# A change to a kernel

A Trainium2 kernel in raw Bass. Each change is traced through the code before it is run; then its result is given, and at the end why.

## The inputs

From the reference program:

~~~python
D_MODEL = 1024
BATCH = 1
SEQ = 512
DEPTH = 2
HEAD_DIM = 64
N_HEADS = D_MODEL // HEAD_DIM
D_FF = 4 * D_MODEL
DECAY_LORA = 64
AAA_LORA = 64
GATE_LORA = 160
N_SHIFT_MIX = 6
BLOCK_Q = 128
N_A_LAYERS = DEPTH // 2
N_B_LAYERS = DEPTH - N_A_LAYERS
NORM_EPS = 1e-6
GN_EPS = 64e-5
DEPTH_2 = 1
N_HEADS_2 = 8
N_KV = 2
GQA = N_HEADS_2 // N_KV
CMP_BLOCK = 32
CMP_STRIDE = 16
SLC_BLOCK = 64
N_SLC = 16
WINDOW = 512
Q_BLOCK = 128
SLC_Q_BLOCK = 64
FORCE_SCORE = 1e4
SCALE = 1.0 / math.sqrt(HEAD_DIM)
CONV_WIDTH = D_MODEL
CONV_K = 3
D_FF_2 = 4 * D_MODEL
EPS = 1e-6
NEG_INF = -1e30
QW = N_HEADS_2 * HEAD_DIM
KVW = N_KV * HEAD_DIM
SPLITS = (QW, KVW, KVW, KVW, KVW, KVW, KVW, 3 * N_HEADS_2,
          CONV_WIDTH, CONV_WIDTH, CONV_WIDTH, D_MODEL, D_MODEL)
PROJ_WIDTH = sum(SPLITS)
SPLIT_POINTS = tuple(int(v) for v in np.cumsum(SPLITS)[:-1])
_drawn_inputs = setup_inputs
def setup_inputs(seed=0):
    out = dict(first_inputs(seed))
    for name, value in second_inputs(seed + 1).items():
        if name != "x":
            out[name + "_2"] = value
    return out
def setup_inputs(seed=0):
    import zlib
    import numpy as np
    out = dict(_drawn_inputs(seed))
    spreads = {}
    factors = {'rwkv_w1': 8.0,
     'rwkv_w2': 8.0,
     'rwkv_a0': 3.702,
     'rwkv_a1': 3.836,
     'rwkv_a2': 3.842,
     'rwkv_k_k': 3.873,
     'rwkv_k_a': 2.891,
     'rwkv_lnx_w': 3.375,
     'rwkv_lnx_b': 8.0,
     'kv_norm_g': 3.979,
     'k_norm_g': 7.141,
     'attn_norm_g': 7.238,
     'q_norm_g': 7.419,
     'q_norm_g_2': 6.502,
     'k_norm_g_2': 7.362,
     'cmp_pos_k_2': 8.0,
     'cmp_pos_v_2': 2.741}
    for name, (base, spread) in spreads.items():
        noise = np.random.default_rng([zlib.crc32(name.encode()), seed]).standard_normal(out[name].shape)
        drawn = base * np.exp(spread * noise) if base else spread * noise
        out[name] = __import__('jax').numpy.asarray(drawn.astype(out[name].dtype))
    for name, factor in factors.items():
        out[name] = (out[name] * factor).astype(out[name].dtype)
    return out
~~~

## The kernel

This version passes the check below. Parts that the changes do not touch are left out, as marked.

~~~python
from contextlib import ExitStack
import numpy as np
import concourse.bass as bass
from concourse import mybir
F32 = mybir.dt.float32
F32R = mybir.dt.float32r
ALU = mybir.AluOpType
ACT = mybir.ActivationFunctionType
AX = mybir.AxisListType.X
BF16 = mybir.dt.bfloat16
P = 128
T = 512
D = 1024
DT = D // P
HD = 64
# ... lines 16 to 20 left out
TH = T // 2
# ... lines 22 to 27 left out
CMPB = 32
# ... lines 29 to 107 left out
def build(nc, xT, stream, vecs, consts, consts2, cmpw, out):
    def at(name, shape, off, dt=F32):
        return nc.alloc_sbuf_tensor_at(name, shape, dt, offset=off)
# ... lines 111 to 122 left out
    at_of = {"rstd": o + 192, "tmpA": o + 192 + 2048, "tmpB": o + 192 + 4096, "ssq": o + 192 + 6144}
    rstd = at("rstd", [P, T], o + 192)
    tmpA = at("tmpA", [P, T], o + 192 + 2048)
    tmpB = at("tmpB", [P, T], o + 192 + 4096)
    ssq = at("ssq", [P, T], o + 192 + 6144)
# ... lines 128 to 140 left out
    tmp = [tmpA, tmpB]
# ... lines 142 to 156 left out
    AG = at("AG", full, zone(3))
# ... lines 158 to 176 left out
    ST = ssq
    kkR = at("kkR", [P, T], at_of["ssq"], F32R)
    boR = at("boR", [P, T], at_of["tmpA"], F32R)
    gnR = at("gnR", [P, T], at_of["ssq"], F32R)
    idB = at("idB", [P, P], at_of["tmpB"], BF16)
    unB = at("unB", [P, C], at_of["tmpB"] + 256, BF16)
    knR = at("knR", [P, T], zone(9, 2048), F32R)
    qnR = at("qnR", [P, T], zone(9, 4096), F32R)
    qkR = at("qkR", [P, T], zone(6, 13440), F32R)
    sgH = at("sgH", [P, 2, T], zone(7), F32R)
    sgL = at("sgL", [P, 2, T], zone(7, 4096), F32R)
    G = at("G", full, zone(6))
    oH = at("oH", [P, 2, DT, P], zone(5), F32R)
    oL = at("oL", [P, 2, DT, P], zone(5, 8192), F32R)
    pH = at("pH", [P, 2, DT, P], zone(9), F32R)
    pL = at("pL", [P, 2, DT, P], zone(9, 8192), F32R)
    YH = at("YH", full, zone(1), F32R)
    YL = at("YL", full, zone(2), F32R)
    HH = at("HH", full, zone(4), F32R)
    HL = at("HL", full, zone(5), F32R)
    HQ = at("HQ", full, zone(6), F32R)
    LQ = at("LQ", full, zone(7), F32R)
    hidH = [at(f"hidH{b}", [P, 4, T], zone(6 + b), F32R) for b in range(2)]
    hidL = [at(f"hidL{b}", [P, 4, T], zone(6 + b, 8192), F32R) for b in range(2)]
    relT = at("relT", [P, 2, T], zone(8))
    sqrT = at("sqrT", [P, 2, T], zone(8, 4096))
    FH = at("FH", [P, 7, 4, P], zone(4), F32R)
    FL = at("FL", [P, 7, 4, P], zone(5), F32R)
    zT = [[relT[:, 0, :], relT[:, 1, :]], [at("relA", [P, T], zone(4, 14336))[:, :], at("relB", [P, T], zone(5, 14336))[:, :]]]
# ... lines 206 to 214 stand in the diff
    QR = at("QR", full, zone(8))
    krow = at("krow", [P, T], zone(9))
    qrow = at("qrow", [P, T], zone(9, 6144))
    OH = at("OH", full, zone(8), F32R)
    OL = at("OL", full, zone(0), F32R)
    CC = at("CC", full, zone(6))
    CU = at("CU", full, zone(7))
    ZH = at("ZH", full, zone(0), F32R)
    ZL = at("ZL", full, zone(1), F32R)
    SG = at("SG", full, zone(8))
    MX = at("MX", full, zone(9))
    R1 = at("R1", full, zone(0))
    R2 = at("R2", [P, 3, T], zone(1))
    GT = at("GT", [P, QT, 32], zone(1, 6144))
    V3 = at("V3", [P, 2, QT, P], zone(6))
    KC = at("KC", [P, CMPB], zone(6, 4096))
    VC = at("VC", [CMPB, P], zone(6, 4224))
    CE = at("CE", [P, 2, CMPB, CMPN], zone(6, 4736))
    KCA = at("KCA", [P, 2, CMPB], zone(6, 12928), F32R)
    KCB = at("KCB", [P, 2, CMPB], zone(6, 13184), F32R)
    K2A = at("K2A", [P, 2, 2, T], zone(6, 4736), F32R)
    K2B = at("K2B", [P, 2, 2, T], zone(1, 7168), F32R)
    CW = at("CW", [P, 2, 2048], zone(7))
    NHi = at("NHi", [P, 4, T], zone(0), F32R)
    NLo = [at(f"NLo{b}", [P, 2, T], zone(b, 8192 - 8192 * b), F32R) for b in range(2)]
# ... lines 240 to 243 left out
    qkrow = at("qkrow", [P, T], at_of["ssq"])
    KS = at("KS", [P, 2, CMPB], zone(6, 15488))
    def attention_buffers(tag, work, pairs, consts_at, masks_at):
        return dict(P=at("pr" + tag, [P, 4, T], zone(work)), PT=at("pt" + tag, [P, 4, QT, P], zone(work, 8192)),
                    QA=at("qa" + tag, [P, 2, 2, T], zone(pairs), F32R), QB=at("qb" + tag, [P, 2, 2, T], zone(pairs, 8192), F32R),
                    c2=at("c2" + tag, [P, NC2], consts_at), msk=at("mk" + tag, [P, NMASK], masks_at, BF16),
                    id=at("ib" + tag, [P, P], masks_at + 512, BF16), col=at("cl" + tag, [P, 4, 3, 2], masks_at + 768))
# ... lines 251 to 284 left out
    with ExitStack() as ctx:
# ... lines 286 to 300 left out
        for name, first, value in (("fa_k_hi", "z_new", 40), ("fa_k_b", "z", 40), ("fa_k_lo", "q_new", 52), ("fa_rc", "gram_read", 40),
# ... lines 302 to 305 left out
                                   ("prod", "mix_t", 24), ("chain", "mix_m", 24), ("snap", "mix_hi", 24), ("form_lo", "mix_lo", 24),
                                   ("form_hi", "lora_read", 16), ("form_sum", "rkv_read", 24), ("relu", "kn_rest", 8),
                                   ("x_scaled", "kk_spread", 8), ("x_sum", "bo_spread", 8), ("x_form_hi", "tok_done", 24), ("x_form_lo", "k_scaled", 8)):
# ... lines 309 to 317 left out
        def count(name, value):
            first, before = shared.get(name, (name, 0))
            return S(first), before + value
# ... lines 321 to 325 left out
        ps = ctx.enter_context(nc.psum_tensor("ps", [P, 8, T], F32))
# ... lines 327 to 335 left out
        def pair_number(m, i, r):
            return 12 * m + 4 * i + r
# ... lines 338 to 360 left out
        def _(sp):
# ... lines 362 to 374 left out
            def rest(first, n, i=None):
                for j in range(n):
                    b = first + j if i is None else i * RAW + j
                    sp.wait_ge(S("split_ready"), b - (RAW - 1))
                    src = stream[b] if i is None else stream[bass.ds(b, 1)].squeeze(0)
                    sp.dma_start(raw[:, j, :], src).then_inc(S(f"raw_in{j}"), 16)
# ... lines 381 to 393 left out
        def _(pool):
# ... lines 395 to 416 left out
            def lo_apart(b, j):
                hi, lo = APART[b]
                pool.tensor_tensor(lo, raw[:, j, :].rearrange("p (k m) -> p k m", k=DT), hi.bitcast(F32), ALU.subtract)\
                    .then_inc(S("split_ready"), 1)
            def split_lo(j, a, z, b=None):
                s = SLOT.get(b, j % SPL)
                return pool.tensor_tensor(wlo[:, s, a:z, :], raw[:, j, a * P:z * P].rearrange("p (k m) -> p k m", k=z - a),
                                          whi[:, s, a:z, :].bitcast(F32), ALU.subtract)
# ... lines 425 to 461 left out
            def form_lows(m, i, r):
                for p in range(7):
                    pool.wait_ge(*count("form_hi", 7 * pair_number(m, i, r) + p + 1))
                    low = pool.tensor_tensor(FL[:, p, :, :], form_source(m, r, p), FH[:, p, :, :].bitcast(F32), ALU.subtract)
# ... lines 466 to 490 left out
            def attend(tag, units, B, src, last_split, gate=None, keys=None, beside=None, first=None, new=None):
                per_pair = len([x for x in units if x[1] == 0])
                def stack(p, hp, normalised):
# ... lines 494 to 507 left out
                    pool.tensor_scalar(B["QA"][h, p % 2, hp, :], src(p)[h, :], 1.0, 0.0, ALU.mult, ALU.add).then_inc(count(f"{tag}_q_nat", 0)[0], 1)
# ... lines 509 to 589 left out
        UP_BANKS = [4, 6, 7, 0, 1]
        @block.tensor
        def _(pe):
            def three(acc, w, hi, lo, start, stop):
                s, k = w
                pe.matmul(acc, whi[:, s, k, :], hi, start=start, stop=False)
                pe.matmul(acc, whi[:, s, k, :], lo, start=False, stop=False)
                return pe.matmul(acc, wlo[:, s, k, :], hi, start=False, stop=stop)
            def norm_mean(n):
                pe.wait_ge(S("norm_sum"), DT * n + DT)
                pe.matmul(ps[:, 4, :], one.to_broadcast([P, P]), ssq[:, :], start=True, stop=True)\
                    .then_inc(S("norm_mean"), 1)
            def head_sums(tag, i, n, bank=5, src=lambda i: tmp[i % 2][:, :]):
                pe.wait_ge(*count(f"{tag}_sq", i + 2))
                for t in (i, i + 1):
                    pe.matmul(ps[64 * (t % 2):64 * (t % 2) + 64, bank, :], gather_heads(t), src(t),
# ... lines 606 to 621 left out
            def lora_up(first, end):
# ... lines 623 to 626 left out
                for t in range(first, end):
# ... lines 628 to 631 left out
                    acc = ps[:, UP_BANKS[t % len(UP_BANKS)], :]
                    pe.matmul(acc, upH[r, e, :], loH[r, :], start=True, stop=False)
                    pe.matmul(acc, upH[r, e, :], loL[r, :], start=False, stop=False)
                    mm = pe.matmul(acc, upL[r, e, :], loH[r, :], start=False, stop=True)
# ... lines 636 to 671 left out
            def tokens(u):
                src, ready = [(Kk, "kt"), (AG, "bt"), (Vv, "rkv_read")][u // 8]
# ... lines 674 to 689 left out
                for j in range(4):
                    mm = pe.transpose(ps[:, token_bank(u), j * P:(j + 1) * P], src[:, 4 * g + j, n * P:(n + 1) * P], ident)
# ... lines 692 to 745 left out
            def gram(bank, n, lhs, rhs, turned=False):
                for p in range(DT):
                    for hp in range(2):
                        for c in range(2):
                            mm = pe.matmul(square(bank + hp, 1 - c if turned else c, hp, p), lhs[half(hp), p, tokens_of(n, c)],
                                           rhs[half(hp), p, tokens_of(n, c)], start=p == 0, stop=True, skip_group_check=True)
# ... lines 752 to 763 left out
            def add_identity(bank):
                pe.matmul(ps[:, bank, :].rearrange("p (a b) -> p a b", a=DT), idB[:, :], unB[:, :].unsqueeze(1).to_broadcast([P, DT, C]),
                          start=False, stop=True, skip_group_check=True).then_inc(count("id_added", 0)[0], 1)
# ... lines 767 to 771 left out
            def level_update(hp, last=False):
                for p in range(DT):
                    for c in range(2):
                        if not last:
                            mt = pe.matmul(square(4 + hp, c, hp, p), mQ[half(1 - c), hp, p, :], mZ[half(1 - c), hp, p, :],
                                           start=False, stop=True, skip_group_check=True)
                        mq = pe.matmul(square(6 + hp, 1 - c, hp, p), mZ[half(1 - c), hp, p, :], mQ[half(1 - c), hp, p, :],
                                       start=False, stop=True, skip_group_check=True)
# ... lines 780 to 782 left out
            for n in range(QT):
# ... lines 784 to 823 left out
                for hp in range(2):
                    pe.wait_ge(S("gram_read"), 10 * n + 8 + hp)
                    for p in range(DT):
                        for c in range(2):
                            mm = pe.matmul(square(2 + hp, side(c, hp), hp, p), mK[half(c), hp, p, :], Vtok[half(c), n, head(hp, p)],
                                           start=p == 0, stop=False, skip_group_check=True)
                mm.then_inc(S("v_product"), 1)
                pe.wait_ge(S("gram_read"), 10 * n + 10)
                for p in range(DT):
                    for c in range(2):
                        for hp in range(2):
                            mm = pe.matmul(ps[half(hp), 4 + c, p * HD:(p + 1) * HD], Ktok[half(c), n, head(hp, p)], Vtok[half(c), n, head(hp, p)],
                                           start=p == 0, stop=False, skip_group_check=True)
                mm.then_inc(S("state_sum"), 1)
                for c in range(2):
# ... lines 839 to 843 left out
                    for p in range(DT):
                        for hp in range(2):
                            mm = pe.matmul(square(2 + hp, side(c, hp), hp, p), KN[half(hp), p, tc], ST[half(hp), p * HD:(p + 1) * HD],
                                           start=False, stop=True, skip_group_check=True)
# ... lines 848 to 851 left out
                    for hp in range(2):
                        mm = pe.matmul(ps[half(hp), 4 + c, :], ident[half(hp), half(hp)], ST[half(hp), :], start=False, stop=False, skip_group_check=True)
                    mm.then_inc(S("state_sum"), 1)
                    if c == 0:
                        pe.wait_ge(S("q_new"), 13 * n + 13)
                        for p in range(DT):
                            for m in range(2):
                                for hp in range(2):
                                    mm = pe.matmul(ps[half(hp), 6 + m, p * HD:(p + 1) * HD], Vtok[half(m), n, head(hp, p)], mRK[half(m), hp, p, :],
                                                   start=p == 0, stop=False, skip_group_check=True)
# ... lines 862 to 871 left out
                    for p in range(DT):
                        for hp in range(2):
                            mm = pe.matmul(ps[half(hp), 6 + c, p * HD:(p + 1) * HD], ST[half(hp), p * HD:(p + 1) * HD], Rr[half(hp), p, tc],
                                           start=False, stop=False, skip_group_check=True)
# ... lines 876 to 879 left out
                    for p in range(DT):
                        for hp in range(2):
                            mm = pe.matmul(ps[half(hp), 4 + c, p * HD:(p + 1) * HD], Btok[k, n, head(hp, p)], mT[k, hp, p, :],
                                           start=False, stop=True, skip_group_check=True)
# ... lines 884 to 887 left out
                    for p in range(DT):
                        for hp in range(2):
                            mm = pe.matmul(ps[half(hp), 6 + c, p * HD:(p + 1) * HD], mT[k, hp, p, :], mRB[k, hp, p, :],
                                           start=False, stop=True, skip_group_check=True)
# ... lines 892 to 948 left out
            def mlp(m, norm, hi, lo):
# ... lines 950 to 956 left out
                        return mm
                    for j in range(4):
                        ready(b + j)
                        if first:
                            pe.wait_ge(S("x_up"), DT * norm - 3 + j)
                        if free:
                            pe.wait_ge(S("rel"), 8 * m + g * 4 + j - 3)
                        if first and j == 0:
                            steps(0, 0, 6)
                            ready(b + 1)
                            pe.wait_ge(S("x_up"), DT * norm - 2)
                            steps(1, 0, 2)
                            steps(0, 6, DT).then_inc(S("blk"), 1)
                        else:
                            steps(j, 2 if first and j == 1 else 0, DT).then_inc(S("blk"), 1)
                        if first and j == 1:
                            norm_mean(norm)
                def pair_up(i, r):
                    Q, b = pair_number(m, i, r), pair_block(m, i, r)
                    if r == 0:
                        pe.wait_ge(S("rel"), 8 * m + 8)
                    for p, (bank, start) in enumerate([(0, True), (1, True), (2, True), (3, True), (0, False), (2, False), (3, False)]):
                        if r == 0:
                            pe.wait_ge(*count("x_form_lo", 7 * m + p + 1))
                        if p < 5:
# ... lines 982 to 994 stand in the diff
                        if j == 0:
                            pe.wait_ge(S("hid"), FT * m + g * 4 + 4)
                        free = None if first and j < 2 else ("down", DOWNS * m + g * 4 + j - 1)
                        if last and j >= 2:
                            free = ("x_up", DT * norm + 2 * j - 2)
                        wide_tiles(b + j, (base + j) % SPL, j, 0, (hidH[buf], lambda k: hidL[buf][:, k, :]), free)
                up(base, 0, first=True, free=False)
                up(base + 4, 1)
                down(base + 8, 0, 0, first=True)
                with pe.Fori(0, 3) as i:
                    pair_up(i, 0)
                    pair_up(i, 1)
                    down(base + 16 + i * 16, i * 2 + 1, 1)
                    pair_up(i, 2)
                    pair_up(i, 3)
                    down(base + 24 + i * 16, i * 2 + 2, 0)
                down(base + 60, 7, 1, last=True)
            pe.wait_ge(S("y_done"), NCH)
            for i in range(DT + 3):
                if i < DT:
                    if i >= 4:
                        pe.wait_ge(S("gn_c"), i - 3)
                    pe.matmul(ps[:, i % 4, :], const("bones"), Rr[:, i, :], start=True, stop=True).then_inc(S("gn_mean"), 1)
                if i >= 4 and i % 2 == 0:
                    head_sums("gn", i - 4, DT, 5, bonus_of)
            GATE_BANKS = [6, 7, 4, 0, 1, 2, 3, 6]
            g0, y0 = START["gate_up"], START["rwkv_o"]
            def gate_tile(e):
# ... lines 1023 to 1029 left out
                acc = ps[:, GATE_BANKS[e], :]
                mm = three(acc, (g0 % SPL, e), sgH[:, 0, :], sgL[:, 0, :], True, False)
                if e == 7:
                    mm.then_inc(S("blk"), 1)
                mm = three(acc, ((g0 + 1) % SPL, e), sgH[:, 1, :], sgL[:, 1, :], False, True)
                mm.then_inc(S("gate_up") if e < 7 else S("blk"), 1)
            def y_apart(e, k):
                acc = ps[:, e, :]
                wH, wL = APART[y0 + e]
                pe.matmul(acc, wH[:, k, :], YH[:, k, :], start=k == 0, stop=False)
                pe.matmul(acc, wH[:, k, :], YL[:, k, :], start=False, stop=False)
                mm = pe.matmul(acc, wL[:, k, :], YH[:, k, :], start=False, stop=k == DT - 1)
# ... lines 1042 to 1106 left out
            def attend(tag, units, B, keys_of, values_of, bias_rows, after, outs, beside=None, second=None):
# ... lines 1108 to 1110 left out
                def scores(u):
# ... lines 1112 to 1117 left out
                    for hp in range(2):
                        bank = 2 * (u % 2) + hp
                        acc = ps[:, bank, 0:n]
# ... lines 1121 to 1123 left out
                        pe.matmul(acc, B["QA"][:, p % 2, hp, q], ka[:, 0:n], start=True, stop=False)
                        pe.matmul(acc, B["QB"][rows, p % 2, hp, q], kb[rows, 0:n], start=False, stop=False)
                        if name == "cmp":
                            mm = pe.matmul(acc, B["id"][:, :], mask(B, "cneg", i), start=False, stop=True)
# ... lines 1128 to 1350 left out
        def _(act):
# ... lines 1352 to 1357 left out
            def mark(ins, name):
                first = shared.get(name, (name, 0))[0]
                ticks[first] = ticks.get(first, 0) + 1
                ins.then_inc(S(first), 1)
# ... lines 1362 to 1495 left out
            for n in range(QT):
# ... lines 1497 to 1510 left out
                for lv in range(5):
# ... lines 1512 to 1515 left out
                    for hp in range(2):
                        act.wait_ge(S("q"), 10 * n + 2 * lv + hp + 1)
                        if lv == 4 and hp:
                            for c in range(2):
                                to, of = slice(c * HD, c * HD + HD), slice(HD - c * HD, P - c * HD)
                                mark(act.activation(mQ[to, hp, :, :], heads_of(6 + hp, of), ACT.Copy), "q_new")
# ... lines 1522 to 1532 left out
            def head_squares(tag, n, src, after):
                for i in range(n):
# ... lines 1535 to 1537 left out
                    mark(act.activation(tmp[i % 2][:, :], src(i), ACT.Square), f"{tag}_sq")
# ... lines 1539 to 1541 left out
            def mlp(m, norm):
# ... lines 1543 to 1569 left out
                    weight_high(6)
                    squared(1, 0)
                    weight_high(7)
                    squared(1, 1)
                    square_high(1, 0)
                    x_form_high(0)
                    x_form_high(1)
                    weight_high(8)
                    squared(1, 2)
                    square_high(1, 1)
                    x_form_high(2)
                    x_form_high(3)
                    weight_high(9)
                    squared(1, 3)
                    square_high(1, 2)
                    x_form_high(4)
                    square_high(1, 3)
                    x_form_high(5)
                    x_form_high(6)
                    weight_high(10)
                    weight_high(11)
                def x_form_high(p):
                    n = (0, 1, 3, None, 2, 4, 5)[p]
                    if p in (0, 3):
                        act.wait_ge(*count("x_scaled", DT * m + DT))
# ... lines 1595 to 1602 stand in the diff
                        act.wait_ge(S("blk"), base + 8)
                    if p in SUMS_DONE:
                        act.wait_ge(*count("form_sum", 4 * Q + SUMS_DONE[p]))
                    if p < 5:
                        act.wait_ge(*count("prod", 5 * Q - 4 + p))
                    else:
                        act.wait_ge(S("blk"), b + p - 4 - (6 if r % 2 == 0 else 2))
                    act.activation(FH[:, p, :, :], form_source(m, r, p), ACT.Copy).then_inc(count("form_hi", 0)[0], 1)
# ... lines 1611 to 1633 stand in the diff
                def hidden_high(i, r, o):
                    g, j = 2 * i + 2 + r // 2, 2 * (r % 2) + o
                    act.wait_ge(S("full"), FT * m + g * 4 + j + 1)
                    act.activation(hidH[r // 2][:, j, :], sqrT[:, o, :], ACT.Copy).then_inc(S("hidhi"), 1)
                def turn_of_pairs(i, r):
                    n = r + 1
                    for p in range(7):
                        form_high(i, r, p)
# ... lines 1642 to 1661 stand in the diff
                    hidden_high(i, n, 1)
                first_group()
                second_group()
                with act.Fori(0, 3) as i:
                    turn_of_pairs(i, 0)
                    turn_of_pairs(i, 2)
            act.wait_ge(S("y_done"), NCH)
            act.sem_inc(S("rec_done"), 1)
            mark(act.activation(sgH[:, :, :], sgF[:, :, :], ACT.Copy), "sg_hi")
            for i in range(DT):
                act.wait_ge(S("gn_c"), i + 1)
                mark(act.activation(bon[:, i, :] if i < 6 else tmp[i - 6][:, :], Rr[:, i, :], ACT.Square), "gn_sq")
            head_root("gn", DT, 5, epsg)
            def gate_read(e):
                if e < 7:
                    act.wait_ge(S("gate_up"), e + 1)
                else:
                    act.wait_ge(S("blk"), START["gate_up"] + 2)
                mark(act.activation(G[:, e, :], ps[:, (6, 7, 4, 0, 1, 2, 3, 6)[e], :], ACT.Copy), "gn_aff")
            for e in range(6):
                gate_read(e)
            for i in range(DT):
                act.wait_ge(S("y_gated"), i + 1)
                mark(act.activation(YH[:, i, :], tmp[i % 2][:, :], ACT.Copy), "y_hi")
                if i == 0:
# ... lines 1687 to 1697 left out
            link(act.activation(ssq[0:16, :], ssq[0:16, :], ACT.Identity, bias=vcol("f_bias")[0:16, :]), "f_logit")
            link(act.activation(frow[0:16, :], ssq[0:16, :], ACT.Abs))
# ... lines 1700 to 1714 left out
            def attend(tag, units, B, src, dst, extras, outs, beside=None, stacked=False):
                per_pair = len([x for x in units if x[1] == 0])
                pairs = len(units) // per_pair
                def queries(p):
# ... lines 1719 to 1721 left out
                    for hp in range(2):
                        mark(act.activation(B["QA"][across(hp), p % 2, hp, :], src(p)[data(hp), :], ACT.Copy), f"{tag}_q_dup")
# ... lines 1724 to 1867 left out
        def _(dve):
# ... lines 1869 to 1874 left out
            def mark(ins, name):
                first = shared.get(name, (name, 0))[0]
                ticks[first] = ticks.get(first, 0) + 1
                ins.then_inc(S(first), 1)
            def norm_sum(n, i):
                dve.wait_ge(S("norm_sq"), DT * n + i + 1)
                if i == 0:
                    mark(dve.tensor_copy(ssq[:, :], tmp[0][:, :]), "norm_sum")
                else:
                    dve.wait_ge(S("norm_sum"), DT * n + i)
                    mark(dve.tensor_tensor(ssq[:, :], ssq[:, :], tmp[i % 2][:, :], ALU.add), "norm_sum")
# ... lines 1886 to 1910 left out
            def x_lo(i):
                dve.wait_ge(S("x_hi"), i + 1)
                mark(dve.scalar_tensor_tensor(XL[:, i, :], X[:, i, :], vcol("norm_g", i), XH[:, i, :].bitcast(F32), ALU.mult, ALU.subtract), "x_lo")
# ... lines 1914 to 1934 left out
            mark(dve.tensor_tensor(loL[:, :], loF[:, :], loH[:, :].bitcast(F32), ALU.subtract), "lo_split")
# ... lines 1936 to 1945 left out
            def mix_lo(n):
# ... lines 1947 to 1949 left out
                link(dve.tensor_tensor(lo, mixM[:, n % 2, :], hi.bitcast(F32), ALU.subtract), "mix_lo")
            def low_part(b):
                j, s = b % RAW, b % SPL
                dve.wait_ge(S("hi_ready"), b + 1)
                dve.tensor_tensor(wlo[:, s, :, :], raw[:, j, :].rearrange("p (k m) -> p k m", k=DT),
                                  whi[:, s, :, :].bitcast(F32), ALU.subtract).then_inc(S("split_ready"), 1)
# ... lines 1956 to 1973 left out
            def scan(e):
                dve.wait_ge(S("lora_read"), 2 * e + 1)
                mark(dve.tensor_tensor_scan(DEC[:, e, :], ssq[:, :], Rr[:, e, :], 0.0, ALU.mult, ALU.add), "scan")
# ... lines 1977 to 1981 left out
            link(dve.memset(ssq[:, :], 1.0))
            link(dve.memset(ssq[:, ::C], 0.0))
# ... lines 1984 to 2020 left out
            def low_rows(rows, src, name):
                for r in (slice(32, 48), slice(96, 112)):
                    mark(dve.tensor_tensor(rows[r, :], src[r, :], rows[r, :].bitcast(F32), ALU.subtract), name)
# ... lines 2024 to 2109 left out
            def split_input(i, gain, g0, hi, lo):
                dve.wait_ge(S("normed_hi"), ticks.get("normed_lo", 0) + 1)
                mark(dve.scalar_tensor_tensor(lo[:, i, :], X[:, i, :], vcol(gain, g0 + i), hi[:, i, :].bitcast(F32), ALU.mult, ALU.subtract), "normed_lo")
# ... lines 2113 to 2116 left out
                    if e >= lag:
                        split_input(e - lag, *after)
                        if lag == 0 or e < DT - 1:
                            norm_sum(n, e - lag)
                if lag:
                    split_input(DT - 1, *after)
                    norm_sum(n, DT - 2)
                    norm_sum(n, DT - 1)
            def scaled(phase, dst, factor=None, only=None):
                for e in range(COUNT[phase]) if only is None else [only]:
                    dve.wait_ge(S("blk"), START[phase] + e + 1)
                    mark(dve.tensor_tensor(dst(e), ps[:, e % 4, :], (rstd if factor is None else factor)[:, :], ALU.mult), phase)
            def head_recip(tag, low, factor=None, rows=rstd):
                dve.wait_ge(*count(f"{tag}_norm", 1))
                link(dve.reciprocal(rows[0:112, :], rows[0:112, :]))
                if factor is not None:
                    link(dve.tensor_scalar(rows[0:112, :], rows[0:112, :], factor, None, ALU.mult))
                link(dve.tensor_copy(low[0:112, :], rows[0:112, :]))
                low_rows(low, rows, f"{tag}_root")
            def mlp(m, norm, after=None):
                base = START[f"mlp{m}"]
                gain = [("mlp_g", 0), ("mlp_g", 8), ("norm2", 0)][m]
                def x_scaled(e):
                    mark(dve.scalar_tensor_tensor(XR[:, e, :], X[:, e, :], vcol(gain[0], gain[1] + e), rstd[:, :], ALU.mult, ALU.mult), "x_scaled")
                XQ = {(a, c): XR[:, 4 * a - 4:4 * a, TH * c - TH:TH * c] for a in (1, 2) for c in (1, 2)}
# ... lines 2142 to 2148 stand in the diff
                        ins = dve.scalar_tensor_tensor(out, XQ[1, 1], -1.0, XQ[1, 2], ALU.mult, ALU.subtract)
                    elif p == 4:
                        ins = dve.tensor_tensor(out, XQ[2, 1], XQ[1, 1], ALU.subtract)
                    elif p == 5:
                        ins = dve.tensor_tensor(out, XQ[1, 2], XQ[2, 2], ALU.subtract)
                    else:
# ... lines 2155 to 2163 stand in the diff
                    if n < 2:
                        dve.wait_ge(S(f"raw_in{j}"), (turn + 1) * 16)
                    if n == 0:
                        dve.wait_ge(S("split_ready"), b - 6)
                    if n >= 2:
                        dve.wait_ge(*count("form_sum", 4 * Q + n - 1 + (n == 3)))
# ... lines 2170 to 2198 stand in the diff
                    dve.tensor_tensor(hidL[r // 2][:, j, :], sqrT[:, o, :], hidH[r // 2][:, j, :].bitcast(F32), ALU.subtract).then_inc(S("hid"), 1)
                def group_of_pairs(i, r):
                    n = r + 1
                    form_sum(i, n, 0)
                    form_sum(i, n, 1)
                    difference(i, r)
# ... lines 2205 to 2210 stand in the diff
                    difference(i, n)
                    hidden_low(i, r, 0)
# ... lines 2213 to 2218 stand in the diff
                    b = base + o
                    dve.wait_ge(S("hi_ready"), b + 1)
                    dve.tensor_tensor(wlo[:, b % SPL, :, :], raw[:, b % RAW, :].rearrange("p (k m) -> p k m", k=DT), whi[:, b % SPL, :, :].bitcast(F32),
                                      ALU.subtract).then_inc(S("split_ready"), 1)
                def read(g, j):
                    dve.wait_ge(S("blk"), base + 4 * g + j + 1)
                    if g or j >= 2:
                        dve.wait_ge(S("full"), FT * m + g * 4 + j - 1)
                    dve.scalar_tensor_tensor(relT[:, j % 2, :], ps[:, j, :], 0.0, rstd[:, :], ALU.max, ALU.mult).then_inc(S("rel"), 1)
                def square_low(g, j):
                    dve.wait_ge(S("hidhi"), FT * m + g * 4 + j + 1)
                    dve.tensor_tensor(hidL[g][:, j, :], sqrT[:, j % 2, :], hidH[g][:, j, :].bitcast(F32), ALU.subtract).then_inc(S("hid"), 1)
                def first_group():
                    read(0, 0)
                    read(0, 1)
                    weight_low(4)
                    read(0, 2)
                    square_low(0, 0)
                    x_scaled(0)
                    x_scaled(1)
                    square_low(0, 1)
                    read(0, 3)
                    weight_low(5)
                    x_scaled(2)
                    x_scaled(3)
# ... lines 2244 to 2315 left out
            mark(dve.tensor_tensor(sgL[:, :, :], sgF[:, :, :], sgH[:, :, :].bitcast(F32), ALU.subtract), "sg_split")
# ... lines 2317 to 2319 left out
            def out_low(b, hi, lo):
                dve.wait_ge(S("hi_ready"), b + 1)
                dve.tensor_tensor(lo, raw[:, b % RAW, :].rearrange("p (k m) -> p k m", k=DT), hi.bitcast(F32), ALU.subtract)\
# ... lines 2323 to 2329 left out
            for n in range(DT + 2):
# ... lines 2331 to 2334 left out
                if 0 <= i:
                    dve.wait_ge(S("y_hi"), i + 1)
                    mark(dve.tensor_tensor(YL[:, i, :], tmp[i % 2][:, :], YH[:, i, :].bitcast(F32), ALU.subtract), "y_lo")
# ... lines 2338 to 2355 left out
            scaled("kv_f", lambda e: ssq[:, :])
# ... lines 2357 to 2364 left out
            for e in range(DT):
                scaled("fox_q", lambda e: QR[:, e, :], only=e)
                if e == 1:
                    dve.wait_ge(S("f_log"), 1)
                    link(dve.scalar_tensor_tensor(frow[0:16, :], ssq[0:16, :], 0.0, frow[0:16, :], ALU.min, ALU.subtract))
                    link(dve.tensor_tensor_scan(ssq[0:16, :], one[0:16, :].to_broadcast([16, T]), frow[0:16, :], 0.0, ALU.mult, ALU.add))
# ... lines 2371 to 2380 left out
            mark(dve.tensor_scalar(fbias[0:16, :], ssq[0:16, :], -1.0, None, ALU.mult), "f_bias")
            head_recip("qn2", qnR, 1.0 / 8, qrow)
            dve.wait_ge(S("f_bias_hi"), 1)
            mark(dve.tensor_tensor(fbiasR[:, 1, :], fbias[:, :], fbiasR[:, 0, :].bitcast(F32), ALU.subtract), "f_bias_lo")
            values_scaled(0, 0)
            def first_stack(hp):
                h = data(hp)
                dve.wait_ge(*count("fa_k_hi", hp + 1))
                mark(dve.tensor_tensor(KSA[across(hp), 0, hp, :], KF[h, 0, :], KSA[h, 0, hp, :].bitcast(F32), ALU.subtract), "fa_k_lo")
                dve.wait_ge(*count("fa_q_nat", hp + 1))
                mark(dve.tensor_tensor(AF["QB"][h, 0, hp, :], QR[h, 0, :], AF["QA"][h, 0, hp, :].bitcast(F32), ALU.subtract), "fa_q_lo")
# ... lines 2392 to 2401 left out
            def attend(tag, units, B, src, dst, lo, outs, gate=None, fox_keys=None, beside=None, stacked=False):
# ... lines 2403 to 2406 left out
                def queries(p, heads=(0, 1)):
                    for hp in heads:
                        h = data(hp)
                        if fox_keys is not None:
                            dve.wait_ge(*count("fa_k_hi", 2 * p + hp + 1))
                            mark(dve.tensor_tensor(KSA[across(hp), p % 2, hp, :], fox_keys(p)[h, :], KSA[h, p % 2, hp, :].bitcast(F32), ALU.subtract), "fa_k_lo")
                        dve.wait_ge(*count(f"{tag}_q_nat", 2 * p + hp + 1))
                        mark(dve.tensor_tensor(B["QB"][h, p % 2, hp, :], src(p)[h, :], B["QA"][h, p % 2, hp, :].bitcast(F32), ALU.subtract), f"{tag}_q_lo")
# ... lines 2415 to 2442 left out
                def output(p):
                    dve.wait_ge(*count(f"{tag}_out_hi", p + 1))
                    mark(dve.tensor_tensor(lo(p), ps[:, outs[p % len(outs)], :], dst[:, p, :].bitcast(F32), ALU.subtract), f"{tag}_out_lo")
# ... lines 2446 to 2496 left out
            link(dve.tensor_tensor(ssq[:, :], rstd[:, :], rstd[:, :], ALU.mult))
            scaled("conv_c", lambda e: CC[:, e, :], ssq)
# ... lines 2499 to 2509 left out
            for e in range(DT):
# ... lines 2511 to 2515 left out
                mark(dve.tensor_tensor(ZL[:, e, :], tmp[e % 2][:, :], ZH[:, e, :].bitcast(F32), ALU.subtract), "z_lo")
# ... lines 2517 to 2535 left out
            for e in range(6):
                scaled("nsa_kv", lambda e: R1[:, 4 + e, :] if e < 4 else R2[:, e - 4, :], only=e)
                if e in (2, 3):
                    kv = e - 2
                    dve.wait_ge(*count("nsa_kv", e + 1))
                    for g in range(2):
                        n = (CMPN + 1 - g) // 2
                        src = R1[:, 4 + e, 16 * g:16 * g + 32 * n].rearrange("p (c w) -> p w c", w=CMPB)
                        pos = vec[:, VOFF["pos_k"] + CMPB * kv:VOFF["pos_k"] + CMPB * (kv + 1)].unsqueeze(2).to_broadcast([P, CMPB, n])
                        mark(dve.tensor_tensor(CE[:, kv, :, g::2], src, pos, ALU.add), "ce" if g else "dve_chain")
# ... lines 2546 to 2562 left out
            for hp in range(2):
                dve.wait_ge(S("kc_hi"), hp + 1)
                mark(dve.tensor_tensor(KCA[across(hp), hp, :], KC[data(hp), :], KCA[data(hp), hp, :].bitcast(F32), ALU.subtract), "kc_done")
            for i in range(2):
                for hp in range(2):
                    dve.wait_ge(S("k2_hi"), 2 * i + hp + 1)
                    mark(dve.tensor_tensor(K2A[across(hp), i, hp, :], tmp[i][data(hp), :], K2A[data(hp), i, hp, :].bitcast(F32), ALU.subtract), "k2_lo")
# ... lines 2570 to 2575 left out
            for hp in range(2):
                h = data(hp)
                dve.wait_ge(*count("na_q_nat", hp + 1))
                mark(dve.tensor_tensor(A2["QB"][h, 0, hp, :], R1[h, 0, :], A2["QA"][h, 0, hp, :].bitcast(F32), ALU.subtract), "na_q_lo")
# ... lines 2580 to 2588 left out
            for j in range(4):
                for o in range(2):
# ... lines 2591 to 2599 left out
                    mark(dve.scalar_tensor_tensor(ML[:, e, :], MX[:, e, :], 0.5, MH[:, e, :].bitcast(F32), ALU.mult, ALU.subtract), "lo_mx")
            third = START["out"] + 2
            dve.wait_ge(S("hi_ready"), third + 1)
            dve.tensor_tensor(woL[:, :, :], raw[:, third % RAW, :].rearrange("p (k m) -> p k m", k=DT), woH[:, :, :].bitcast(F32), ALU.subtract)\
# ... lines 2604 to 2607 left out
def arrange(x):
# ... lines 2609 to 2611 left out
    halves = lambda w: w.reshape(2, 4, P, 4, 2, P).transpose(0, 3, 2, 4, 1, 5).reshape(-1, P, D)
# ... lines 2613 to 2627 left out
    cut = np.cumsum([0, 512] + [128] * 6 + [24] + [D] * 5)
    part = [win[:, cut[i]:cut[i + 1]] for i in range(13)]
    wa = f["w_branch_a_2"][0][heads].reshape(4, P, 4, 2, P).transpose(2, 1, 3, 0, 4).reshape(4, P, D)
    blocks = [
# ... lines 2632 to 2636 left out
        kmajor(f["kv_w"][:, D:2 * D]), halves(f["attn_w_o"][0]), mlp(f["mlp_w_in"][1], f["mlp_w_out"][1]),
# ... lines 2638 to 2668 left out
~~~

## The check

Each version is built for the chip and then run in the instruction-level simulator with its race detector on. The run must end, and the outputs must be finite and agree with the reference within bounds. A version can fail by a data race, a semaphore race, a deadlock, NaN or inf, wrong values, a read of memory that it has not written, or a refusal by the build. The simulator fills memory that was never written with NaN and refuses most reads of bytes that still belong to an earlier tile.

## Change 1, to the kernel above

~~~diff
--- before.py
+++ after.py
@@ -206,9 +206,9 @@
     XR = at("XR", full, zone(9))
     SW = at("SW", [P, 2, 4, T], zone(9))
     form_at = [zone(p // 2, 8192 * (p % 2)) if p < 6 else zone(8, 8192) for p in range(7)]
-    BH = [at(f"BH{p}", [P, 4, TH], form_at[p], F32R) for p in range(7)]
-    BL = [at(f"BL{p}", [P, 4, TH], form_at[p] + 4096, F32R) for p in range(7)]
-    BF = [at(f"BF{p}", [P, 4, TH], form_at[p] + 4096) for p in range(7)]
+    BX = [at(f"BX{p}", [P, 4, 2, TH], form_at[p], F32R) for p in range(7)]
+    BZ = [at(f"BZ{p}", [P, 4, 2, TH], form_at[p]) for p in range(7)]
+    BH, BL, BF = [b[:, :, 0, :] for b in BX], [b[:, :, 1, :] for b in BX], [b[:, :, 1, :] for b in BZ]
     KF = at("KF", full, zone(0))
     frow = at("frow", [P, T], zone(9, 8192))
     V2 = at("V2", tok, zone(2))
@@ -982,13 +982,12 @@
                             pe.wait_ge(*count("form_lo", 5 * Q + p + 1))
                         else:
                             pe.wait_ge(S("split_ready"), b + p - 4)
-                        pe.wait_ge(*[count("snap", 2 * Q), count("chain", 5 * Q - 4), count("chain", 5 * Q - 1), count("chain", 5 * Q),
-                                     count("snap", 2 * Q + 1), count("chain", 5 * Q + 2), count("chain", 5 * Q + 3)][p])
-                        acc = ps[:, bank, 0:TH]
+                        pe.wait_ge(*[count("chain", 9 * Q - 4), count("chain", 9 * Q - 8), count("chain", 9 * Q - 3), count("chain", 9 * Q - 1),
+                                     count("snap", 2 * Q + 1), count("chain", 9 * Q + 2), count("chain", 9 * Q + 3)][p])
                         for k in range(4):
-                            pe.matmul(acc, FH[:, p, k, :], BH[p][:, k, :], start=start and k == 0, stop=False, skip_group_check=True)
-                            pe.matmul(acc, FH[:, p, k, :], BL[p][:, k, :], start=False, stop=False, skip_group_check=True)
-                            mm = pe.matmul(acc, FL[:, p, k, :], BH[p][:, k, :], start=False, stop=k == 3, skip_group_check=True)
+                            pe.matmul(ps[:, bank, :], FH[:, p, k, :], BX[p][:, k, :, :].rearrange("p a t -> p (a t)"), start=start and k == 0,
+                                      stop=False, skip_group_check=True)
+                            mm = pe.matmul(ps[:, bank, TH:T], FL[:, p, k, :], BH[p][:, k, :], start=False, stop=k == 3, skip_group_check=True)
                         mm.then_inc(count("prod", 0)[0] if p < 5 else S("blk"), 1)
                 def down(b, g, buf, first=False, last=False):
                     for j in range(4):
@@ -1595,8 +1594,8 @@
                         src = XR[:, 0:4, 0:TH] if p == 0 else XR[:, 4:8, TH:T]
                     else:
                         act.wait_ge(*count("x_sum", 5 * m + n))
-                        src = BF[p][:, :, :]
-                    mark(act.activation(BH[p][:, :, :], src, ACT.Copy), "x_form_hi")
+                        src = BF[p]
+                    mark(act.activation(BH[p], src, ACT.Copy), "x_form_hi")
                 def form_high(i, r, p):
                     Q, b = pair_number(m, i, r), pair_block(m, i, r)
                     if r == 0:
@@ -1611,23 +1610,17 @@
                 def snapshot(i, r):
                     Q = pair_number(m, i, r)
                     act.wait_ge(*count("prod", 5 * Q + 1))
-                    act.wait_ge(*count("chain", 5 * Q - 4))
-                    act.activation(tmpB[:, 0:TH], ps[:, 0, 0:TH], ACT.Copy).then_inc(count("snap", 0)[0], 1)
-                def first_quarter(i, r):
+                    act.wait_ge(*count("chain", 9 * Q - 8))
+                    act.activation(tmpB[:, :], ps[:, 0, :], ACT.Copy).then_inc(count("snap", 0)[0], 1)
+                def first_half(i, r):
                     act.wait_ge(*count("prod", 5 * pair_number(m, i, r) + 5))
-                    act.activation(zT[r % 2][0][:, 0:TH], ps[:, 0, 0:TH], ACT.Relu).then_inc(count("snap", 0)[0], 1)
-                def second_quarter(i, r):
-                    z = zT[r % 2][0][:, TH:T]
-                    act.wait_ge(*count("chain", 5 * pair_number(m, i, r) + 4))
-                    act.activation(z, z, ACT.Relu).then_inc(count("relu", 0)[0], 1)
-                def second_tile(i, r):
-                    z = zT[r % 2][1]
-                    act.wait_ge(*count("chain", 5 * pair_number(m, i, r) + 5))
+                    act.activation(zT[r % 2][0][:, 0:TH], ps[:, 0, 0:TH], ACT.Copy).then_inc(count("snap", 0)[0], 1)
+                def positive(i, r, o):
+                    z = zT[r % 2][o]
+                    act.wait_ge(*count("chain", 9 * pair_number(m, i, r) + 7 + 2 * o))
                     act.activation(z, z, ACT.Relu).then_inc(count("relu", 0)[0], 1)
                 def square(i, r, o):
                     Q, g, j = pair_number(m, i, r), 2 * i + 2 + r // 2, 2 * (r % 2) + o
-                    if o == 0:
-                        act.wait_ge(*count("snap", 2 * Q + 2))
                     act.wait_ge(*count("relu", 2 * Q + 1 + o))
                     act.wait_ge(S("hid"), FT * m + g * 4 + j - 1)
                     act.activation(sqrT[:, o, :], zT[r % 2][o], ACT.Square).then_inc(S("full"), 1)
@@ -1642,20 +1635,20 @@
                     snapshot(i, r)
                     for p in range(4):
                         form_high(i, n, p)
-                    first_quarter(i, r)
+                    first_half(i, r)
                     form_high(i, n, 4)
-                    second_quarter(i, r)
+                    positive(i, r, 0)
                     form_high(i, n, 5)
                     form_high(i, n, 6)
-                    second_tile(i, r)
+                    positive(i, r, 1)
                     square(i, r, 0)
                     snapshot(i, n)
                     square(i, r, 1)
                     hidden_high(i, r, 0)
                     hidden_high(i, r, 1)
-                    first_quarter(i, n)
-                    second_quarter(i, n)
-                    second_tile(i, n)
+                    first_half(i, n)
+                    positive(i, n, 0)
+                    positive(i, n, 1)
                     square(i, n, 0)
                     square(i, n, 1)
                     hidden_high(i, n, 0)
@@ -2142,7 +2135,7 @@
                 def x_sum(p):
                     if p == 1:
                         dve.wait_ge(*count("x_scaled", DT * m + DT))
-                    out = BF[p][:, :, :]
+                    out = BF[p]
                     if p == 1:
                         ins = dve.tensor_tensor(out, XQ[1, 1], XQ[2, 2], ALU.add)
                     elif p == 2:
@@ -2155,9 +2148,9 @@
                         ins = dve.scalar_tensor_tensor(out, XQ[2, 1], -1.0, XQ[2, 2], ALU.mult, ALU.subtract)
                     mark(ins, "x_sum")
                 def x_form_low(p):
-                    src = XQ[1, 1] if p == 0 else XQ[2, 2] if p == 3 else BF[p][:, :, :]
+                    src = XQ[1, 1] if p == 0 else XQ[2, 2] if p == 3 else BF[p]
                     dve.wait_ge(*count("x_form_hi", 7 * m + p + 1))
-                    mark(dve.tensor_tensor(BL[p][:, :, :], src, BH[p][:, :, :].bitcast(F32), ALU.subtract), "x_form_lo")
+                    mark(dve.tensor_tensor(BL[p], src, BH[p].bitcast(F32), ALU.subtract), "x_form_lo")
                 def form_sum(i, r, n):
                     Q, b = pair_number(m, i, r), pair_block(m, i, r)
                     j, turn = (base + PAIR_AT[r] + (n > 0)) % RAW, (base + PAIR_AT[r] + (n > 0)) // RAW + 4 * i
@@ -2170,29 +2163,46 @@
                     first = pair_raw(m, r, 0, 0) if n < 2 else SW[:, r % 2, 0 if n == 2 else 2, :]
                     second = pair_raw(m, r, 0, 1) if n == 0 else pair_raw(m, r, 1, 1 if n == 3 else 0)
                     dve.tensor_tensor(SW[:, r % 2, n, :], first, second, ALU.add).then_inc(count("form_sum", 0)[0], 1)
-                V, VT, M2 = tmpA[:, 0:TH], tmpA[:, TH:T], tmpB[:, 0:TH]
+                V, W, M2 = tmpA[:, :], ssq[:, :], tmpB[:, :]
+                def halves(out, of):
+                    return dve.tensor_tensor(out, of[:, 0:TH], of[:, TH:T], ALU.add)
                 def difference(i, r):
                     Q = pair_number(m, i, r)
                     dve.wait_ge(*count("prod", 5 * Q + 2))
                     dve.wait_ge(*count("snap", 2 * Q + 1))
-                    dve.tensor_tensor(V, ps[:, 1, 0:TH], M2, ALU.subtract).then_inc(count("chain", 0)[0], 1)
+                    dve.wait_ge(*count("chain", 9 * Q))
+                    dve.tensor_tensor(V, ps[:, 1, :], M2, ALU.subtract).then_inc(count("chain", 0)[0], 1)
                 def difference_and_third(i, r):
                     Q = pair_number(m, i, r)
                     dve.wait_ge(*count("prod", 5 * Q + 3))
-                    dve.wait_ge(*count("chain", 5 * Q + 1))
-                    dve.tensor_tensor(VT, ps[:, 2, 0:TH], V, ALU.add).then_inc(count("chain", 0)[0], 1)
+                    dve.wait_ge(*count("chain", 9 * Q + 1))
+                    dve.tensor_tensor(W, ps[:, 2, :], V, ALU.add).then_inc(count("chain", 0)[0], 1)
                 def fourth_quarter(i, r):
                     Q = pair_number(m, i, r)
                     dve.wait_ge(*count("prod", 5 * Q + 4))
-                    dve.wait_ge(*count("chain", 5 * Q + 2))
+                    dve.wait_ge(*count("chain", 9 * Q + 2))
+                    dve.tensor_tensor(W, ps[:, 3, :], W, ALU.subtract).then_inc(count("chain", 0)[0], 1)
                     dve.wait_ge(S("full"), FT * m + 4 * (2 * i + 2 + r // 2))
-                    dve.tensor_tensor(zT[r % 2][1][:, TH:T], ps[:, 3, 0:TH], VT, ALU.subtract).then_inc(count("chain", 0)[0], 1)
+                    dve.wait_ge(*count("chain", 9 * Q + 3))
+                    halves(zT[r % 2][1][:, TH:T], W).then_inc(count("chain", 0)[0], 1)
+                def first_quarter(i, r):
+                    z = zT[r % 2][0][:, 0:TH]
+                    dve.wait_ge(*count("snap", 2 * pair_number(m, i, r) + 2))
+                    dve.tensor_tensor(z, ps[:, 0, TH:T], z, ALU.add).then_inc(count("chain", 0)[0], 1)
                 def second_quarter(i, r):
+                    Q = pair_number(m, i, r)
                     dve.wait_ge(S("blk"), pair_block(m, i, r) + 1)
-                    dve.tensor_tensor(zT[r % 2][0][:, TH:T], ps[:, 2, 0:TH], V, ALU.add).then_inc(count("chain", 0)[0], 1)
+                    dve.wait_ge(*count("chain", 9 * Q + 4))
+                    dve.tensor_tensor(W, ps[:, 2, :], V, ALU.add).then_inc(count("chain", 0)[0], 1)
+                    dve.wait_ge(*count("chain", 9 * Q + 6))
+                    halves(zT[r % 2][0][:, TH:T], W).then_inc(count("chain", 0)[0], 1)
                 def third_quarter(i, r):
+                    Q = pair_number(m, i, r)
                     dve.wait_ge(S("blk"), pair_block(m, i, r) + 2)
-                    dve.tensor_tensor(zT[r % 2][1][:, 0:TH], V, ps[:, 3, 0:TH], ALU.subtract).then_inc(count("chain", 0)[0], 1)
+                    dve.wait_ge(*count("chain", 9 * Q + 7))
+                    dve.tensor_tensor(V, V, ps[:, 3, :], ALU.subtract).then_inc(count("chain", 0)[0], 1)
+                    dve.wait_ge(*count("chain", 9 * Q + 8))
+                    halves(zT[r % 2][1][:, 0:TH], V).then_inc(count("chain", 0)[0], 1)
                 def hidden_low(i, r, o):
                     g, j = 2 * i + 2 + r // 2, 2 * (r % 2) + o
                     dve.wait_ge(S("hidhi"), FT * m + g * 4 + j + 1)
@@ -2205,6 +2215,7 @@
                     difference_and_third(i, r)
                     fourth_quarter(i, r)
                     form_sum(i, n, 2)
+                    first_quarter(i, r)
                     form_sum(i, n, 3)
                     second_quarter(i, r)
                     third_quarter(i, r)
@@ -2213,6 +2224,7 @@
                     difference_and_third(i, n)
                     hidden_low(i, r, 1)
                     fourth_quarter(i, n)
+                    first_quarter(i, n)
                     second_quarter(i, n)
                     third_quarter(i, n)
                 def weight_low(o):
~~~

### Trace

1. The diff, hunk by hunk.
- Buffers: `BX[p]`/`BZ[p]` [P,4,2,TH] replace `BH`/`BL`/`BF`, which become strided views at `form_at[p]`.
- PE `pair_up`: one 512-column matmul against `[BH|BL]` plus one of `FL` into `TH:T`; banks 0 to 3; waits on `chain` restated at 9 per pair.
- ACT `x_form_high`: operands become views.
- ACT `snapshot`, `first_half`, `positive`, `square`: `tmpB` and bank 0 in full width; Relu moves after the sum; the `snap` wait in `square` is removed.
- ACT `turn_of_pairs`: the new names in the old places.
- DVE `x_sum`, `x_form_low`: views.
- DVE chain: `V`=`tmpA`, `W`=`ssq`, `M2`=`tmpB`, all 512 wide; nine `chain` increments.
- DVE `group_of_pairs`: two `first_quarter` calls inserted.

2. Do the new views overlap anything? `BX[p]` takes 4·2·256·4 = 8192 bytes, equal to the old 4096 + 4096. `BF` and `BL` are the same bytes, and `x_form_low` subtracts in place element for element, as its old form did. The rearrange `p a t -> p (a t)` joins 2·256 contiguous elements into 512, and the output is 512 fp32, one 2 KiB bank, which the Trainium skill gives as the limit. Closed.

3. Is the arithmetic kept? The left half gathers FH·BH, the right half FH·BL + FL·BH. `start` clears the bank's bits at p = 0..3, k = 0; p = 4, 5, 6 add onto banks 0, 2, 3. With z00 = bank 0 after p4, V = p1 − p0, W = p2 + V, then p3 − W, the halves are added before Relu everywhere. The signs are those of the removed lines. Values are kept.

4. Do the PE waits match the nine increments? The DVE order per pair is: difference 1, third 2, fourth W 3, halves 4, first quarter 5, second W 6, halves 7, third V 8, halves 9. Previous readers are bank 0 at 9(Q−1)+5 = 9Q−4, bank 1 at 9Q−8, bank 2 at 9Q−3, bank 3 at 9Q−1. Reuse inside a pair waits for `snap` 2Q+1, then `chain` 9Q+2 and 9Q+3. All agree. At Q = 0 the shared base 24 makes the first wait 20, already met.

5. Are V and W ordered on DVE? Overwriting V waits for `9 * Q`; W in place waits for 9Q+2; the next write of W waits for 9Q+4, after the halves read; V in place waits for 9Q+7; its halves wait for 9Q+8. `ssq` was last read by `norm_mean`, which PE runs during `up(base, 0, first=True)`, before any pair product. `positive` waits for 9Q+7 and 9Q+9, so each tile is whole before Relu, which also replaces the removed `snap` wait in `square`. Closed.

6. Can the inserted `first_quarter` always be reached and released? DVE in `group_of_pairs(i, 0)`, with n = 1, issues `fourth_quarter(i, r)`, `form_sum(i, n, 2)`, `first_quarter(i, r)`, `form_sum(i, n, 3)`. The third begins with `dve.wait_ge(*count("snap", 2 * pair_number(m, i, r) + 2))`. At m = 0, i = 0, r = 0, that is `snap` 2 (plus base 24). The first `snap` of this pair comes from `snapshot`, the second from `first_half`.

7. What stands before `first_half(i, r)` on ACT? `snapshot(i, r)`, then `for p in range(4): form_high(i, n, p)`, then `first_half(i, r)`. So `form_high(0, 1, 3)` must issue first. It carries `if p in SUMS_DONE: act.wait_ge(*count("form_sum", 4 * Q + SUMS_DONE[p]))`. The table `SUMS_DONE` and `form_source` are left out, so which sum form 3 reads has to come from the printed arithmetic.

8. Call the weight quarters A = raw(0,0), B = raw(0,1), C = raw(1,0), Dq = raw(1,1). The printed `form_sum` gives S0 = A+B, S1 = A+C, S2 = S0+C, S3 = S2+Dq. The input forms are p0 X11, p1 X11+X22, p2 −(X11+X12), p3 X22, p4 X21−X11, p5 X12−X22, p6 −(X21+X22).
- z00 = p0+p4 = A·X11+B·X21 forces F4 = B, F0 = A+B.
- z10 = p1−p0−p3−p6 = C·X11+Dq·X21 forces F6 = Dq, F1 = A+B+C and, from the X22 terms, F3 = F1+Dq = A+B+C+Dq.
- z11 = p3−p2−p1+p0 with F2 = C then gives C·X12+Dq·X22, as it must.
So F3 is S3, the output of `form_sum(…, 3)`, the fourth and last sum of the pair.

9. A passing kernel therefore has to hold `form_high(i, n, 3)` until `form_sum` reaches 4(Q+1)+4; a lesser count would let ACT read SW slot 3 before it is written. The only instruction that supplies that increment is `form_sum(i, n, 3)`. Before the change DVE ran it straight after `form_sum(i, n, 2)`, with nothing waiting for ACT between them.

10. Follow the cycle at m = 0, i = 0, r = 0. DVE stops at `first_quarter(0, 0)` for `snap` 2. ACT has issued `snapshot(0, 0)` and `form_high(0, 1, 0..2)` and stops at `form_high(0, 1, 3)` for `form_sum` 8. That increment is in DVE's `form_sum(0, 1, 3)`, after the stopped instruction. The second `snap` is in ACT's `first_half(0, 0)`, after the stopped instruction. The Trainium skill states under engine queue depths that ACT and DVE are strict FIFO, so neither can pass its stopped instruction. PE and Pool increment neither semaphore in the lines that serve these names, and even if p4 of pair 0 finishes, ACT does not reach its reader.

11. The second insertion, `first_quarter(i, n)` after `fourth_quarter(i, n)`, has no such crossing: ACT runs `first_half(i, n)` after `hidden_high(i, r, 1)`, which waits only for `full`, and no form of a later pair stands between. It closes, but is not reached.

12. Weighing: layout, arithmetic, counts and buffer reuse hold. One fault remains, and it does not depend on timing: ACT needs the fourth sum before it copies half of bank 0, and DVE needs that copy before it makes the fourth sum. The first trip of the pair loop should stop there, before any output. The only unseen link is the entry of `SUMS_DONE` for p = 3, which the algebra fixes. The forecast is a deadlock.

Verdict before the run: it deadlocks (chance of passing: 4 in 100).

### Result

The version deadlocked.

~~~text
DeadlockException: Deadlock detected!
simulate(): machine quiescent with 23 timeline(s) still parked — deadlock:
  core 0 I-15067: parked on SemWait { wait: SyncWait { sync_type: semaphore, id: 139, ant_name: Some("rkv_read"), wait_mode: sem_ge_reg, wait_value: None, wait_reg: Some("Activation_tmp_15063") }, receive_overhead_ns: 4 }
  core 0 I-18335: parked on SemWait { wait: SyncWait { sync_type: semaphore, id: 190, ant_name: Some("mix_hi"), wait_mode: sem_ge_reg, wait_value: None, wait_reg: Some("DVE_tmp_18332") }, receive_overhead_ns: 7 }
  core 0 I-21350: parked on SemWait { wait: SyncWait { sync_type: semaphore, id: 109, ant_name: Some("split_ready"), wait_mode: sem_ge_reg, wait_value: None, wait_reg: Some("SP_tmp_288") }, receive_overhead_ns: 0 }
  core 0 I-6376: parked on SemWait { wait: SyncWait { sync_type: semaphore, id: 189, ant_name: Some("mix_m"), wait_mode: sem_ge_reg, wait_value: None, wait_reg: Some("PE_tmp_6373") }, receive_overhead_ns: 29 }
[cut]
~~~

## Trying a fix

Step 10 named the cycle. The message shows its shared semaphores: DVE on `mix_hi` (`snap` 2), Activation on `rkv_read` (`form_sum` 8), PE likely on `mix_m` (`chain` 5). The text is cut and values are hidden. Swapping `first_quarter` with `form_sum(i, n, 3)` breaks it.

~~~diff
--- before.py
+++ after.py
@@ -2216,6 +2216,6 @@
                     fourth_quarter(i, r)
                     form_sum(i, n, 2)
+                    form_sum(i, n, 3)
                     first_quarter(i, r)
-                    form_sum(i, n, 3)
                     second_quarter(i, r)
                     third_quarter(i, r)
~~~

`form_sum(i, n, 3)` no longer stands behind `snap`, so form 3 can issue and `first_half` can follow. `first_quarter` stays the fifth `chain` increment, before `second_quarter`, so all nine counts keep their meaning. No buffer moves. The remaining risk is a second fault past the old stop: later trips, the wider use of `ssq` and `tmpB`, or a left-out name that shares `mix_m` above its old total. A pass is likely. Chance of passing: 83 in 100.

The patched version passed the check.

The run confirms that the swap clears this deadlock and that the remaining pairs, counts and buffers agree in the simulator; the patched version was not run on a chip. It cures the fault: the fourth sum no longer waits behind `snap` 2Q+2, which `first_half` raises. What the try says of `snap` holds for that count alone: `difference(i, r)`, ahead of the sum, still waits for `snap` 2Q+1, which `snapshot` raises before form 3. Only the placing of `first_quarter(i, r)` between the two sums is given up. The call `first_quarter(i, n)` needed no mending. That form 3 needs `form_sum` 8 rests on the trace's algebra, since `SUMS_DONE` is left out.

## Why change 1 failed

An engine with a strict FIFO queue, which the Trainium skill gives ACT and DVE, must not wait for an increment that another engine can issue only after a later instruction of the waiting engine's stream. Before the change `form_sum(i, n, 3)` directly followed `form_sum(i, n, 2)`, so no wait on `snap` 2Q+2 held the sum back. The code creates the cycle and the FIFO closes it, so a chip should hang too (not run).

The trace in hindsight. The forecast was right, by the right cause, and step 10 decided it. Steps 8 and 9 rested on the left-out `SUMS_DONE` and `form_source`; the algebra, recomputed, gives form 3 as A+B+C+Dq. Step 10's remark on Pool also leans on left-out lines: no printed call makes the sums of the even pairs, so left-out lines, of DVE itself or of another engine, raise `form_sum` for those. The deadlock shows that this did not release form 3. Step 12 is wrong to call the entry of `SUMS_DONE` the only unseen link: `form_source` and the calls that make the even pairs' sums are left out too. The pass of the patched version settles, for the simulator, the doubts over layout, sign and counts in steps 2 to 5, and the second insertion in step 11, which it keeps.

To carry over. When work that waits on another engine is inserted into a strict FIFO stream such as DVE's, check whether the awaited instruction stands behind something, on that engine or on a further one, that needs a later instruction of the stream being edited.
